# A change to a kernel

A Trainium2 kernel in Tile. Each change is traced through the code before it is run; then its result is given, and at the end why.

## The inputs

From the reference program:

~~~python
D_MODEL = 2048
BATCH = 1
SEQ = 256
DEPTH = 2
GRID_W = 64
CTX_LEN = 256
D_MIX = D_MODEL
SGU_WIDTH = D_MIX // 2
SGU_GROUPS = 8
SGU_GROUP_DIM = SGU_WIDTH // SGU_GROUPS
CHUNK = 128
ATTN_WIDTH = D_MIX - SGU_WIDTH
HEAD_DIM = 128
N_Q_HEADS = ATTN_WIDTH // HEAD_DIM
N_KV_HEADS = 2
KV_WIDTH = N_KV_HEADS * HEAD_DIM
Q_BLOCK = 128
ROPE_THETA = 10000.0
EPS = 1e-6
SPLIT_POINTS = (
    SGU_WIDTH,
    2 * SGU_WIDTH,
    3 * SGU_WIDTH,
    3 * SGU_WIDTH + ATTN_WIDTH,
    3 * SGU_WIDTH + ATTN_WIDTH + KV_WIDTH,
    3 * SGU_WIDTH + ATTN_WIDTH + 2 * KV_WIDTH,
)
KV_START = SPLIT_POINTS[3]
KV_END = SPLIT_POINTS[5]
D_IN = SPLIT_POINTS[5] + ATTN_WIDTH
kernel_name = "hybrid_sgu_gqa_prefix_dit_block"
_drawn_inputs = setup_inputs
def setup_inputs(seed: int = 0) -> dict:
    key = jax.random.key(seed)
    ks = jax.random.split(key, 16)
    f32 = jnp.float32
    nrm = lambda k, shape: jax.random.normal(k, shape, f32)
    return {
        "x": nrm(ks[0], (BATCH, SEQ, D_MODEL)),
        "c": nrm(ks[1], (BATCH, D_MODEL)),
        "ctx": nrm(ks[2], (BATCH, CTX_LEN, D_MODEL)),
        "c_ctx": nrm(ks[3], (D_MODEL,)),
        "norm_w": 1.0 + 0.02 * nrm(ks[4], (DEPTH, D_MODEL)),
        "w_mod": 0.5 * D_MODEL ** -0.5 * nrm(ks[5], (DEPTH, D_MODEL, 3 * D_MODEL)),
        "b_mod": 0.01 * nrm(ks[6], (DEPTH, 3 * D_MODEL)),
        "w_in": D_MODEL ** -0.5 * nrm(ks[7], (DEPTH, D_MODEL, D_IN)),
        "w_sgu": CHUNK ** -0.5 * nrm(ks[8], (DEPTH, SGU_GROUPS, CHUNK, CHUNK)),
        "b_sgu": 1.0 + 0.02 * nrm(ks[9], (DEPTH, SGU_GROUPS, CHUNK)),
        "v_norm_w": 1.0 + 0.02 * nrm(ks[10], (DEPTH, SGU_GROUPS, SGU_GROUP_DIM)),
        "q_norm_w": 1.0 + 0.02 * nrm(ks[11], (DEPTH, HEAD_DIM)),
        "k_norm_w": 1.0 + 0.02 * nrm(ks[12], (DEPTH, HEAD_DIM)),
        "w_out": D_MIX ** -0.5 * nrm(ks[13], (DEPTH, D_MIX, D_MODEL)),
    }
def setup_inputs(seed=0):
    import zlib
    import numpy as np
    out = dict(_drawn_inputs(seed))
    spreads = {}
    factors = {'ctx': 5.516,
     'norm_w': 8.0,
     'b_mod': 6.729,
     'b_sgu': 8.0,
     'v_norm_w': 8.0,
     'q_norm_w': 8.0,
     'k_norm_w': 8.0}
    for name, (base, spread) in spreads.items():
        noise = np.random.default_rng([zlib.crc32(name.encode()), seed]).standard_normal(out[name].shape)
        drawn = base * np.exp(spread * noise) if base else spread * noise
        out[name] = __import__('jax').numpy.asarray(drawn.astype(out[name].dtype))
    for name, factor in factors.items():
        out[name] = (out[name] * factor).astype(out[name].dtype)
    return out
~~~

## The kernel

This version passes the check below. Parts that the changes do not touch are left out, as marked.

~~~python
from contextlib import ExitStack
import concourse.bass as bass
import concourse.tile as tile
from concourse import mybir
from concourse._compat import with_exitstack
F32 = mybir.dt.float32
F32R = mybir.dt.float32r
AF = mybir.ActivationFunctionType
ALU = mybir.AluOpType
AX = mybir.AxisListType
PSUM = bass.MemoryType.PSUM
P = 128
D = 2048
KT = D // P
SEQ = 256
CTX = 256
NTOK = SEQ + CTX
D_IN = 5632
EPS = 1e-6
HD = 128
# ... lines 21 to 30 stand in the diff
def mixer_kernel(ctx: ExitStack, tc: tile.TileContext, a, out):
    nc = tc.nc
    V, S, G, T = nc.vector, nc.scalar, nc.gpsimd, nc.tensor
    cp = ctx.enter_context(tc.tile_pool(name="const", bufs=1))
    u8 = ctx.enter_context(tc.tile_pool(name="u8", bufs=13))
    rawp = ctx.enter_context(tc.tile_pool(name="rawp", bufs=1))
    hlp = ctx.enter_context(tc.tile_pool(name="hlp", bufs=3))
    sp = ctx.enter_context(tc.tile_pool(name="small", bufs=2))
    accp = ctx.enter_context(tc.tile_pool(name="accp", bufs=4, space=PSUM))
    modp = ctx.enter_context(tc.tile_pool(name="modp", bufs=1, space=PSUM))
    msp = ctx.enter_context(tc.tile_pool(name="msp", bufs=3, space=PSUM))
    ctx.enter_context(tc.manual_schedule(engines={getattr(mybir.EngineType, e) for e in ("PE", "SP", "DVE", "Activation")}))
    cnt = [0]
    def nm(s):
        cnt[0] += 1
        return f"{s}_{cnt[0]}"
    def big(shape, dt=F32, s="big"):
        return u8.tile(shape, dt, tag="u8", name=nm(s))
    def ptile(shape, dt, s="pt"):
        return u8.tile(shape, dt, tag="pt", name=nm(s), bufs=2)
    def misc(s="ms"):
        return msp.tile([P, 512], F32, tag="ms", name=nm(s))
    def const(shape, s, dt=F32):
        return cp.tile(shape, dt, tag=s, name=nm(s))
    def small(shape, tag, dt=F32, bufs=None):
# ... lines 56 to 71 stand in the diff
    G.dma_start(out=sel, in_=a["sel"])
    ones = const([P, P], "ones")
    V.memset(ones, 1.0)
    nhalf = const([P, 16], "nhalf")
    V.memset(nhalf, -0.5)
# ... lines 77 to 82 stand in the diff
        L = {"l": l}
        bm = const([P, 3 * KT], f"bm{l}")
        nc.sync.dma_start(out=bm, in_=a["bmt"][l])
# ... lines 86 to 107 stand in the diff
            V.tensor_tensor(out=C, in0=cs[:, 0], in1=wb, op=ALU.mult)
            ws4 = view(w, "p (x h d) -> p x h d", x=2, h=2)
            for h in range(2):
                for n in range(NLAT):
                    V.tensor_tensor(
# ... lines 113 to 162 stand in the diff
        ks = slice(kt0, kt0 + n)
        V.tensor_tensor(out=L["B"][:, ks], in0=shift, in1=bc_s(L["bm"], kt0, n, 2), op=ALU.add)
        V.tensor_tensor(out=L["A"][:, ks], in0=scale, in1=bc_s(L["b1"], kt0, n, 2), op=ALU.add)
        V.tensor_tensor(out=L["A"][:, ks], in0=L["A"][:, ks], in1=bc_s(L["nw"], kt0, n, 2), op=ALU.mult)
    def mod_task(row0, ng, ns, pace, finish):
# ... lines 168 to 204 stand in the diff
                t[1] -= 1
                continue
            try:
                t[1] = (next(t[0]) or 1) - 1
            except StopIteration:
                tasks.remove(t)
    def three(ps, lh, rh, first, last):
        (lhi, llo), (rhi, rlo) = lh, rh
        T.matmul(ps, lhi, rhi, start=first, stop=False)
        T.matmul(ps, lhi, rlo, start=False, stop=False)
        T.matmul(ps, llo, rhi, start=False, stop=last)
    class Job:
        def __init__(self, W, col0, kind, n, operand, evac, order=(0, 1, 2, 3), pre=None, post=None):
            self.W, self.col0, self.kind, self.n = W, col0, kind, n
            self.operand, self.evac, self.order = operand, evac, order
            self.pre, self.post = pre, post
            self.ps = {}
        def units(self, i, pc):
            kt0 = 4 * self.order[i // 2] + 2 * (i % 2)
# ... lines 224 to 227 left out
                        self.ps[tt] = accp.tile([P, 512], F32, tag="acc", name=nm("acc"))
# ... lines 229 to 235 left out
            for fb in range(4):
                if first:
                    self.ps[fb] = accp.tile([P, 512], F32, tag="acc", name=nm("acc"))
                ps = self.ps[fb][:, :self.n]
                fs = slice(fb * P, (fb + 1) * P)
                for k in range(2):
                    three(ps, (pc[0][:, k, fs], pc[1][:, k, fs]), self.operand(kt0 + k),
                          first and k == 0, last and k == 1)
                if last:
# ... lines 245 to 264 stand in the diff
                j, i = self.seq[n]
                if i == 0 and j.pre:
                    j.pre()
                for _ in j.units(i, self.pcs[n]):
                    tick()
                if i == 7 and j.post:
                    j.post()
    def rstd_of(ss, n, mean_n):
        r = small([P, 16], "rs", bufs=12)[:, :n]
        V.tensor_scalar(out=r, in0=ss, scalar1=1.0 / mean_n, scalar2=EPS, op0=ALU.mult, op1=ALU.add)
        G.tensor_tensor(out=r, in0=r, in1=nhalf[:, :n], op=ALU.pow)
        return r
    def bc_last(ap, n, w):
        return view(ap, "p (h o) -> p h o", o=1).broadcast_to([P, n, w])
# ... lines 279 to 294 stand in the diff
        qv = view(q, "p h (x e d) -> p h x e d", x=2, e=2)
        Sv = view(L["S" + key][:, tt], "p (o x e d) -> p o x e d", o=1, x=2, e=2)
# ... lines 297 to 302 stand in the diff
        S.copy(hi, ps)
# ... lines 304 to 353 stand in the diff
            vc = slice(hf * HD, (hf + 1) * HD)
            for c in range(nkt):
                kt_ = k0 // P + c
# ... lines 357 to 411 stand in the diff
        G.dma_start(out=ws, in_=a["wst"][l][:, 4 * hf:4 * hf + 4, :])
        bs = const([P, 4, P], "bs")
        load_bc(view(bs, "p g t -> p (g t)"), view(a["b_sgu"][l, 4 * hf:4 * hf + 4], "g t -> (g t)"))
# ... lines 415 to 426 stand in the diff
                op0=ALU.mult, op1=ALU.add)
            yield 1
    def rows_diag(p1, nt):
        r = rstd_of(p1[:, :nt], nt, D)
        dg = t2([P, 512], "dg")
        for t in range(nt):
            V.tensor_scalar(out=dg[:, t * P:(t + 1) * P], in0=ident, scalar1=r[:, t:t + 1], scalar2=None,
                            op0=ALU.mult)
        return dg
    def rows_bc(dg, nt):
        pb = misc("rsb")
        for t in range(nt):
            ts = slice(t * P, (t + 1) * P)
            T.matmul(pb[:, ts], ones, dg[:, ts], start=True, stop=True)
        return pb[:, :nt * P]
    def rstd_rows(sums, n):
        nt = n // P
        p1 = misc("rs1")
        for t in range(nt):
            T.matmul(p1[:, t:t + 1], sums[:, t * P:(t + 1) * P], ones[:, 0:1], start=True, stop=True)
        return rows_bc(rows_diag(p1, nt), nt)
# ... lines 448 to 528 stand in the diff
        ts = slice(tt * P, (tt + 1) * P)
# ... lines 530 to 537 stand in the diff
        def post():
            spawn(sgu_task(L0, S2[hf], hf, NT))
        return Job(w0, VS0 + 512 * hf, "tok", range(NT), lhs0,
                   lambda tt, ps: sgu_v(L0, S2[hf], hf, NT)(tt, ps), pre=pre, post=post)
    def new_mix(g, mk=big):
        MIX[g] = [mk([P, 4, NTOK], F32R, s=n_) for n_ in ("mh", "ml")]
    def gate_job0(col0, func, buf, g=None, mk=big, pre=None, post=None):
# ... lines 545 to 550 left out
    def mix_task(g, buf, wait):
        yield wait
        new_mix(g)
        for fb in range(4):
            to_mix(buf, MIX[g], fb)
            yield 1
    def mix0(kt, ts=slice(0, NTOK)):
        hi, lo = MIX[kt // 4]
        return hi[:, kt % 4, ts], lo[:, kt % 4, ts]
# ... lines 560 to 566 stand in the diff
                G.dma_start(out=x1[s][i], in_=view(a["xT"][8 * i * P:(8 * i + 8) * P, ts], "(k p) t -> p k t", p=P))
    def resid(L, kt, s, ps):
        xs = x1[s][kt // 8][:, kt % 8, :]
# ... lines 570 to 582 stand in the diff
        gate_job0(U0, GELU, lambda: S2[0]),
        gate_job0(ZA0, SILU, lambda: S2[0]),
        gate_job0(ZB0, SILU, lambda: qa0[0], 2, ptile),
        gate_job0(ZB0 + 512, SILU, lambda: qa0[1], 3),
        sgu_job0(1),
        gate_job0(U0 + 512, GELU, lambda: S2[1]),
# ... lines 589 to 592 left out
    h1 = [None, None]
    qkv1 = {}
    def rhs1(kt):
        return h1[0][kt // 8][:, kt % 8, :], h1[0][2 + kt // 8][:, kt % 8, :]
    def lhs1(kt, tt):
        hh = h1[tt // NLAT]
        ts = slice((tt % NLAT) * P, (tt % NLAT + 1) * P)
        return hh[kt // 8][:, kt % 8, ts], hh[2 + kt // 8][:, kt % 8, ts]
    def q_job1(hf):
        def pre():
            if hf == 0:
                qkv1["q"] = big([P, 2, NLAT, 4, P], s="qa")
        def ev(tt, ps):
            S.copy(view(qkv1["q"][:, hf, tt], "p h d -> p (h d)"), ps)
        return Job(w1, Q0 + 512 * hf, "tok", LAT, lhs1, ev, pre=pre)
    done1, S3, MX = [], [], {}
    def kv_pre1():
# ... lines 610 to 616 stand in the diff
                S3.append(big([P, 2, NLAT, 4, P], s="s2"))
        def post():
            spawn(sgu_task(L1, S3[0][:, hf], hf, NLAT))
        return Job(w1, VS0 + 512 * hf, "tok", LAT, lhs1,
                   lambda tt, ps: sgu_v(L1, S3[0][:, hf], hf, NLAT)(tt, ps), pre=pre, post=post)
    def gate_job1(col0, func, buf, g=None):
        def ev(fb, ps):
            if g is not None and fb == 0:
                assert g < 2 or done1
                t_ = big([P, 2, 4, SEQ], F32R, s="mx")
                MX[g] = (t_[:, 0], t_[:, 1])
            gate_evac(func, buf(), SEQ, None if g is None else MX[g])(fb, ps)
        return Job(w1, col0, "feat", SEQ, rhs1, ev)
    def mix1(kt):
        return MX[kt // 4][0][:, kt % 4, :], MX[kt // 4][1][:, kt % 4, :]
# ... lines 632 to 638 stand in the diff
    for hf in range(2):
        jobs += [sgu_job1(hf), gate_job1(U0 + 512 * hf, GELU, lambda hf=hf: S3[0][:, hf]),
                 gate_job1(ZA0 + 512 * hf, SILU, lambda hf=hf: S3[0][:, hf], hf)]
# ... lines 642 to 647 stand in the diff
    def last_unit(n, s, ts):
        _, i = st.seq[n]
        kt0 = 4 * (2, 3, 0, 1)[i // 2] + 2 * (i % 2)
        pc = st.pcs[n]
        for fb in range(4):
            o_ = pl[s][fb // 2][:, (fb % 2) * SEQ:(fb % 2 + 1) * SEQ]
            fs = slice(fb * P, (fb + 1) * P)
            for k in range(2):
                three(o_, (pc[0][:, k, fs], pc[1][:, k, fs]), mix0(kt0 + k, ts),
                      i == 0 and k == 0 and fb % 2 == 0, i == 7 and k == 1 and fb % 2 == 1)
            if fb % 2:
# ... lines 659 to 685 stand in the diff
        for s, ts in both:
            last_unit(n, s, ts)
    for s, ts in both:
        for n in range(n3 + 8 - NHELD, n3 + 8):
            st.ahead(n, None if s else n3 + 8)
            last_unit(n, s, ts)
        spawn(next_task(s))
# ... lines 693 to 699 stand in the diff
    x, c, ctx, c_ctx = f("x"), f("c"), f("ctx"), f("c_ctx")
    per_part = lambda v, n: np.ascontiguousarray(v.reshape(v.shape[0], n, P).transpose(0, 2, 1))
    ar = {}
    ar["xT"] = np.ascontiguousarray(np.concatenate([x.reshape(SEQ, D), ctx.reshape(CTX, D)], axis=0).T)
    ar["cc"] = np.ascontiguousarray(np.stack([c.reshape(KT, P).T, c_ctx.reshape(KT, P).T], axis=-1))
    ar["w_in"], ar["w_out"] = f("w_in"), f("w_out")
# ... lines 706 to 718 left out
    sel = np.zeros((P, 2), np.float32)
# ... lines 720 to 747 left out
~~~

## The check

Each version is built for the chip and then run in the instruction-level simulator with its race detector on. The run must end, and the outputs must be finite and agree with the reference within bounds. A version can fail by a data race, a semaphore race, a deadlock, NaN or inf, wrong values, a read of memory that it has not written, or a refusal by the build. The simulator fills memory that was never written with NaN and refuses most reads of bytes that still belong to an earlier tile. Tile gives a tile its slot at its first write; tiles of one tag take their slots in the order in which the code first writes them, while other ready work may be reordered; a deadlock over slots is found when the kernel is built.

## Change 1, to the kernel above

~~~diff
--- before.py
+++ after.py
@@ -21,10 +21,11 @@
 NLAT = SEQ // P
 NT = NTOK // P
 NHELD = 3
-PACES = ((2, 2), (1, 2), (2, 3))
-RAWS = {"raww": 4, "rawm": 2}
-WAVE = [{2: (0,), 5: (1,), 8: (2,), 11: (3,), 12: (4,)}, {0: (0,), 3: (1,), 5: (2,), 7: (3,), 9: (4,)},
-        {0: (0,), 2: (1,), 4: (2,), 6: (3,), 7: (4,)}]
+LOOK = 3
+WAVE = ((0, 2, 4, 6), 8, 9)
+AHEAD = {"raww": 3, "rawm": 3}
+MOD_PACE = ((2, 2), (2, 1), (4, 4))
+HEAD_PACE = ((1, 1, 1), (2, 1, 2))
 LAT = (0, 1)
 CTXT = (2, 3)
 @with_exitstack
@@ -56,16 +57,11 @@
         kw = {} if bufs is None else {"bufs": bufs}
         return sp.tile(shape, dt, tag=tag, name=nm(tag), **kw)
     def t2(shape, s, dt=F32):
-        return sp.tile(shape, dt, tag="t2", name=nm(s), bufs=5)
+        return sp.tile(shape, dt, tag="t2", name=nm(s), bufs=4)
     def view(ap, pat, **kw):
         return ap.rearrange(pat, **kw)
     cc = const([P, KT, 2], "cc")
     nc.sync.dma_start(out=cc, in_=a["cc"])
-    xT = []
-    for g in range(4):
-        t_ = big([P, 4, NTOK], s="xT")
-        nc.sync.dma_start(out=t_, in_=view(a["xT"][4 * g * P:(4 * g + 4) * P], "(k p) t -> p k t", p=P))
-        xT.append(t_)
     ident = const([P, P], "ident")
     G.dma_start(out=ident, in_=a["ident"])
     sel = const([P, 2], "sel")
@@ -77,6 +73,12 @@
     sc = view(small([P, 2, 512], "scb", bufs=1), "p s (k c) -> p (s k) c", c=64)[:, :, :32]
     V.memset(sc, 0.0)
     S.activation(sc[:, :, 0:2], cc, AF.Silu)
+    ccs = small([32, P], "ccs", bufs=1)
+    G.dma_start(out=ccs, in_=a["ccr"])
+    S.activation(ccs, ccs, AF.Silu)
+    drp = ctx.enter_context(tc.tile_pool(name="dram", bufs=1, space=bass.MemoryType.DRAM))
+    crow = drp.tile([32, P], F32, tag="crow", name="crow")
+    G.dma_start(out=crow, in_=ccs)
     def load_bc(dst, row):
         nc.sync.dma_start(out=dst, in_=row.partition_broadcast(P))
     def layer_consts(l):
@@ -86,22 +88,26 @@
         nw = const([P, KT], f"nw{l}")
         nc.sync.dma_start(out=nw, in_=a["nwt"][l])
         b1 = const([P, KT], f"b1{l}")
-        V.tensor_scalar(out=b1, in0=bm[:, KT:2 * KT], scalar1=1.0, scalar2=None, op0=ALU.add)
         L["bm"], L["nw"], L["b1"] = bm, nw, b1
         for key in "ABG":
             L[key] = const([P, KT, 2], f"mod{key}{l}")
         return L
-    def layer_consts2(l, L):
+    def layer_consts_done(L):
+        V.tensor_scalar(out=L["b1"], in0=L["bm"][:, KT:2 * KT], scalar1=1.0, scalar2=None, op0=ALU.add)
+    def consts_task(l, L):
         vn = const([P, 8], "vn")
         nc.sync.dma_start(out=vn, in_=a["vnt"][l])
         L["vn"] = vn
         cs = t2([P, 2, 2, HD], "cs")
         nc.sync.dma_start(out=cs, in_=a["cossin"])
-        for key, wname, scl in (("k", "k_norm_w", None), ("q", "q_norm_w", HD ** -0.5)):
+        ws = []
+        for key, wname in (("k", "k_norm_w"), ("q", "q_norm_w")):
             w = const([P, HD], "w" + key)
             load_bc(w, a[wname][l])
-            if scl is not None:
-                V.tensor_scalar(out=w, in0=w, scalar1=scl, scalar2=None, op0=ALU.mult)
+            ws.append(w)
+        yield 8
+        V.tensor_scalar(out=ws[1], in0=ws[1], scalar1=HD ** -0.5, scalar2=None, op0=ALU.mult)
+        for key, w in zip("kq", ws):
             C = const([P, NLAT, HD], "C" + key)
             Sn = const([P, NLAT, HD], "S" + key)
             wb = view(w, "p (o d) -> p o d", o=1).broadcast_to([P, NLAT, HD])
@@ -113,50 +119,53 @@
                         out=view(Sn[:, n], "p (x h d) -> p x h d", x=2, h=2)[:, :, h],
                         in0=view(cs[:, 1, n], "p (x h d) -> p x h d", x=2, h=2)[:, :, h],
                         in1=ws4[:, :, 1 - h], op=ALU.mult)
+                yield 1
             L["w" + key], L["C" + key], L["S" + key] = w, C, Sn
-    def raw2(tag, src):
-        r = rawp.tile([P, 2, 512], F32, tag=tag, name=nm(tag), bufs=RAWS[tag])
-        nc.sync.dma_start(out=r, in_=view(src, "(k p) n -> p k n", p=P))
+    def raw2(src):
+        r = rawp.tile([P, 2, 512], F32, tag="raw", name=nm("raw"), bufs=6)
+        if src is not None:
+            nc.sync.dma_start(out=r, in_=view(src, "(k p) n -> p k n", p=P))
         return r
-    def raw_piece(W, col0, h):
-        return raw2("raww", W[2 * h * P:(2 * h + 2) * P, col0:col0 + 512])
-    def split_piece(rs):
+    def split_piece(rs, at_once):
         n = rs.shape[1]
         hi = hlp.tile([P, 2, 512], F32R, tag="hi", name=nm("hi"))[:, :n]
         lo = hlp.tile([P, 2, 512], F32R, tag="lo", name=nm("lo"))[:, :n]
         S.copy(hi, rs)
-        V.tensor_tensor(out=lo, in0=rs, in1=hi.bitcast(F32), op=ALU.subtract)
+        def rest():
+            V.tensor_tensor(out=lo, in0=rs, in1=hi.bitcast(F32), op=ALU.subtract)
+        if at_once:
+            rest()
+        else:
+            later(0, rest)
         return hi, lo
-    def mod_items(L, kt0, n):
-        st = {}
-        wd = 2 * n * P
-        def load(g):
-            def f():
-                st[g] = [rawp.tile([P, 2, 512], F32, tag="raww", name=nm("raww"), bufs=RAWS["raww"]) for _ in range(2)]
-                for h in range(2):
-                    k0 = (4 * g + 2 * h) * P
-                    for o, c0 in ((0, kt0 * P), (n * P, D + kt0 * P)):
-                        nc.sync.dma_start(
-                            out=st[g][h][:, :, o:o + n * P],
-                            in_=view(a["w_mod0"][k0:k0 + 2 * P, c0:c0 + n * P], "(k p) n -> p k n", p=P))
-            return f
-        def compute(g):
-            def f():
-                if g == 0:
-                    st["ps"] = modp.tile([P, 512], F32, tag="mod", name=nm("mod"))
-                for j in range(4):
-                    T.matmul(st["ps"][32 * j:32 * j + 32, :wd], sc[:, 4 * g + j, :], st[g][j // 2][:, j % 2, :wd],
-                             start=(g == 0), stop=(g == 3))
-                if g == 3:
-                    st["part"] = t2([P, 512], "part")[:, :wd]
-                    V.tensor_copy(st["part"], st["ps"][:, :wd])
-            return f
-        def finish():
+    class ModItems:
+        def __init__(self, L, kt0, n):
+            self.L, self.kt0, self.n, self.wd, self.raw = L, kt0, n, 2 * n * P, {}
+        def load(self, g):
+            kt0, n = self.kt0, self.n
+            self.raw[g] = [raw2(None) for _ in range(2)]
+            for h in range(2):
+                k0 = (4 * g + 2 * h) * P
+                for o, c0 in ((0, kt0 * P), (n * P, D + kt0 * P)):
+                    nc.sync.dma_start(
+                        out=self.raw[g][h][:, :, o:o + n * P],
+                        in_=view(a["w_mod0"][k0:k0 + 2 * P, c0:c0 + n * P], "(k p) n -> p k n", p=P))
+        def compute(self, g):
+            wd = self.wd
+            if g == 0:
+                self.ps = modp.tile([P, 512], F32, tag="mod", name=nm("mod"))
+            for j in range(4):
+                T.matmul(self.ps[32 * j:32 * j + 32, :wd], sc[:, 4 * g + j, :], self.raw[g][j // 2][:, j % 2, :wd],
+                         start=(g == 0), stop=(g == 3))
+            if g == 3:
+                self.part = t2([P, 512], "part")[:, :wd]
+                V.tensor_copy(self.part, self.ps[:, :wd])
+        def finish(self):
+            n = self.n
             p2 = view(misc("ab")[:, 0:8], "p (j c) -> p j c", c=2)
             for j in range(2 * n):
-                T.matmul(p2[:, j, :], st["part"][:, j * P:(j + 1) * P], sel, start=True, stop=True)
-            mod_ab(L, p2[:, :n], p2[:, n:2 * n], kt0, n)
-        return [load(g) for g in range(4)], [compute(g) for g in range(4)], finish
+                T.matmul(p2[:, j, :], self.part[:, j * P:(j + 1) * P], sel, start=True, stop=True)
+            mod_ab(self.L, p2[:, :n], p2[:, n:2 * n], self.kt0, n)
     def bc_s(t_, o, n, ns):
         return view(t_[:, o:o + n], "p (j o) -> p j o", o=1).broadcast_to([P, n, ns])
     def mod_ab(L, shift, scale, kt0, n):
@@ -168,37 +177,41 @@
         part = small([P, 32, 2, 4], "mpart", bufs=1)
         junk = modp.tile([P, 512], F32, tag="mod", name=nm("junk"))
         seq = [(q, g) for q in range(4) for g in range(ng)]
-        def load(q, g):
-            r0 = row0 + 256 * g
-            return raw2("rawm", a["w_modt"][r0:r0 + 256, 512 * q:512 * q + 512])
         rs = []
         for i, (q, g) in enumerate(seq):
-            for j in range(len(rs), min(i + RAWS["rawm"], len(seq))):
-                rs.append(load(*seq[j]))
+            for j in range(len(rs), min(i + AHEAD["rawm"], len(seq))):
+                r0, q0 = row0 + 256 * seq[j][1], 512 * seq[j][0]
+                rs.append(raw2(a["w_modt"][r0:r0 + 256, q0:q0 + 512]))
             if g == 0:
                 scb = small([P, 2, 512], "scb", bufs=1)
-                G.dma_start(out=view(scb, "p s k -> p (s k)"), in_=a["ccr"][q].partition_broadcast(P))
-                S.activation(scb, scb, AF.Silu)
-                yield 4
+                G.dma_start(out=view(scb, "p s k -> p (s k)"),
+                            in_=view(crow[8 * q:8 * q + 8, :], "r k -> (r k)").partition_broadcast(P))
+                yield 5
             for b_ in range(2):
-                yield pace[b_]
                 for s_ in range(ns):
                     V.scalar_tensor_tensor(
                         out=junk, in0=rs[i][:, b_, :], scalar=1.0, in1=scb[:, s_, :], op0=ALU.mult, op1=ALU.mult,
                         accum_out=part[:, 2 * g + b_, s_, q:q + 1])
+                yield pace[b_]
         tot = small([P, 32, 2], "mtot", bufs=1)[:, :2 * ng, :ns]
         V.tensor_reduce(out=tot, in_=part[:, :2 * ng, :ns, :], axis=AX.X, op=ALU.add)
         finish(tot)
     def mod_gate(L, ns):
         return lambda tot: V.tensor_tensor(out=L["G"][:, :, 0:ns], in0=tot, in1=bc_s(L["bm"], 2 * KT, KT, ns),
                                            op=ALU.add)
-    def mod_rest(paces):
-        yield from mod_task(0, 8, 2, paces[0], mod_gate(L0, 2))
-        yield from mod_task(D, 16, 2, paces[1], lambda tot: mod_ab(L1, tot[:, :KT], tot[:, KT:], 0, KT))
-        yield from mod_task(3 * D, 8, 1, paces[2], mod_gate(L1, 1))
+    def mod_rest():
+        yield from mod_task(0, 8, 2, MOD_PACE[0], mod_gate(L0, 2))
+        yield from mod_task(D, 16, 2, MOD_PACE[1], lambda tot: mod_ab(L1, tot[:, :KT], tot[:, KT:], 0, KT))
+        yield from mod_task(3 * D, 8, 1, MOD_PACE[2], mod_gate(L1, 1))
     tasks = []
     def spawn(gen, wait=0):
         tasks.append([gen, wait])
+    def later(k, f):
+        def once():
+            f()
+            return
+            yield
+        spawn(once(), k)
     def tick():
         for t in list(tasks):
             if t[1] > 0:
@@ -245,20 +258,23 @@
                     self.evac(fb, ps)
                 if self.n == NTOK or fb % 2:
                     yield
-    LOOK = 2
     class Stream:
         def __init__(self, jobs):
-            self.jobs = jobs
             self.seq = [(j, i) for j in jobs for i in range(8)]
             self.raw, self.pcs, self.nr, self.ns = {}, {}, 0, 0
+        def load_to(self, n):
+            while self.nr < min(n, len(self.seq)):
+                j, i = self.seq[self.nr]
+                k0 = (4 * j.order[i // 2] + 2 * (i % 2)) * P
+                self.raw[self.nr] = raw2(j.W[k0:k0 + 2 * P, j.col0:j.col0 + 512])
+                self.nr += 1
+        def split_to(self, n, at_once=False):
+            while self.ns < min(n, len(self.seq)):
+                self.pcs[self.ns] = split_piece(self.raw[self.ns], at_once)
+                self.ns += 1
         def ahead(self, n, top=None):
-            while self.ns < min(n + LOOK + 1, top or len(self.seq)):
-                while self.nr < min(self.ns + RAWS["raww"], len(self.seq)):
-                    j, i = self.seq[self.nr]
-                    self.raw[self.nr] = raw_piece(j.W, j.col0, 2 * j.order[i // 2] + i % 2)
-                    self.nr += 1
-                self.pcs[self.ns] = split_piece(self.raw[self.ns])
-                self.ns += 1
+            self.split_to(min(n + LOOK, top or len(self.seq)))
+            self.load_to(self.ns + AHEAD["raww"])
         def run(self, first, last):
             for n in range(first, last):
                 self.ahead(n)
@@ -279,16 +295,19 @@
     def head_norm(q, n):
         sq = t2([P, 512], "sq")[:, :n * HD]
         S.activation(view(sq, "p (h d) -> p h d", h=n), q, AF.Square)
+        yield 1
         ss = small([P, 16], "ss", bufs=12)[:, :n]
         V.tensor_reduce(out=ss, in_=view(sq, "p (h d) -> p h d", h=n), axis=AX.X, op=ALU.add)
         r = rstd_of(ss, n, HD)
+        yield 1
         V.tensor_tensor(out=q, in0=q, in1=bc_last(r, n, HD), op=ALU.mult)
     def norm_rope(L, key, q, n, tt):
-        head_norm(q, n)
+        yield from head_norm(q, n)
         if tt >= NLAT:
             wb = view(L["w" + key], "p (o d) -> p o d", o=1).broadcast_to([P, n, HD])
             V.tensor_tensor(out=q, in0=q, in1=wb, op=ALU.mult)
             return
+        yield 1
         C = view(L["C" + key][:, tt], "p (o d) -> p o d", o=1).broadcast_to([P, n, HD])
         tm = t2([P, 512], "sq")[:, :n * HD]
         t2v = view(tm, "p (h x e d) -> p h x e d", h=n, x=2, e=2)
@@ -297,6 +316,7 @@
         for e in range(2):
             V.tensor_tensor(out=t2v[:, :, :, e], in0=qv[:, :, :, 1 - e],
                             in1=Sv[:, :, :, e].broadcast_to([P, n, 2, 32]), op=ALU.mult)
+        yield 1
         V.tensor_tensor(out=q, in0=q, in1=C, op=ALU.mult)
         V.tensor_tensor(out=q, in0=q, in1=view(tm, "p (h d) -> p h d", h=n), op=ALU.add)
     def evac_split(hi, lo, ps):
@@ -304,50 +324,59 @@
         V.tensor_tensor(out=lo, in0=ps, in1=hi.bitcast(F32), op=ALU.subtract)
     def attention_task(L, kv, qa, units, done, pace):
         kT = big([P, 2, 2, NTOK], F32R, s="kT")
+        vs = big([P, 2, NT, 256], F32R, s="vs")
         kh = [view(kv[:, tt, 0:256], "p (h d) -> p h d", h=2) for tt in range(NT)]
-        for tt in range(NT):
-            norm_rope(L, "k", kh[tt], 2, tt)
-            yield 2
-        vs = big([P, 2, NT, 256], F32R, s="vs")
-        for tt in range(NT):
+        ready, nk = set(), []
+        def key(tt):
+            S.copy(vs[:, 0, tt], kv[:, tt, 256:])
+            yield from norm_rope(L, "k", kh[tt], 2, tt)
+            V.tensor_tensor(out=vs[:, 1, tt], in0=kv[:, tt, 256:], in1=vs[:, 0, tt].bitcast(F32), op=ALU.subtract)
+            yield 1
             ps = misc("kt")
             for h in range(2):
                 T.transpose(out=ps[:, h * P:(h + 1) * P], in_=kh[tt][:, h, :], identity=ident)
+            yield 1
             ts = slice(tt * P, (tt + 1) * P)
             evac_split(kT[:, 0, :, ts], kT[:, 1, :, ts], view(ps[:, :256], "p (h d) -> p h d", h=2))
-            evac_split(vs[:, 0, tt], vs[:, 1, tt], kv[:, tt, 256:])
-            if tt == 0:
-                norm_rope(L, "q", qa[units[0][0]][:, units[0][1]], 4, units[0][1])
+            nk.append(tt)
+        def query(u):
+            hf, tt = u
+            yield from norm_rope(L, "q", qa[hf][:, tt], 4, tt)
+            ready.add(u)
+        for tt in range(NT):
+            spawn(key(tt))
             yield 1
+        for u in units[:2]:
+            spawn(query(u))
+            yield 2
         pairs = [(hf, tt, pr) for hf, tt in units for pr in range(2)]
-        def queries(hf, tt, pr):
+        heads = [(p_, i) for p_ in pairs for i in range(2)]
+        def turn_queries(hf, tt, pr):
+            assert (hf, tt) in ready
             ps = misc("qt")
             for i in range(2):
                 T.transpose(out=ps[:, i * P:(i + 1) * P], in_=qa[hf][:, tt, 2 * pr + i, :], identity=ident)
             qT = [small([P, 2, P], f"qT{i}", F32R) for i in range(2)]
-            evac_split(qT[0], qT[1], view(ps[:, :256], "p (h d) -> p h d", h=2))
-            return qT
+            return ps, qT
         def keys(tt):
             k0 = 0 if tt < NLAT else SEQ
             return k0, NTOK - k0, (NTOK - k0) // P
         def scores(hf, tt, qT, i):
-            k0, nk, _ = keys(tt)
-            s_ = misc("s")[:, :nk]
+            k0, n, _ = keys(tt)
+            s_ = misc("s")[:, :n]
             three(s_, (qT[0][:, i], qT[1][:, i]), (kT[:, 0, hf, k0:], kT[:, 1, hf, k0:]), True, True)
             nmx = small([P, 1], "nmx", bufs=4)
             V.tensor_reduce(out=nmx, in_=s_, axis=AX.X, op=ALU.max, negate=True)
-            p_ = small([P, 512], "p")[:, :nk]
+            p_ = small([P, 512], "p")[:, :n]
             sm = small([P, 1], "sm", bufs=4)
             S.activation(p_, s_, AF.Exp, bias=nmx, accum_out=sm)
-            V.reciprocal(sm, sm)
-            V.tensor_scalar(out=p_, in0=p_, scalar1=sm, scalar2=None, op0=ALU.mult)
-            return p_
-        def turn(tt, p_, pt, i):
-            _, nk, nkt = keys(tt)
-            tp = misc("tp")
+            return p_, sm
+        def turn(tt, p_):
+            _, n, nkt = keys(tt)
+            tp = misc("tp")[:, :n]
             for c in range(nkt):
                 T.transpose(out=tp[:, c * P:(c + 1) * P], in_=p_[:, c * P:(c + 1) * P], identity=ident)
-            evac_split(pt[:, 0, :nkt, i, :], pt[:, 1, :nkt, i, :], view(tp[:, :nk], "p (c q) -> p c q", c=nkt))
+            return view(tp, "p (c q) -> p c q", c=nkt)
         def values(hf, tt, pr, pt):
             k0, _, nkt = keys(tt)
             o = misc("o")
@@ -357,55 +386,71 @@
                 three(o[:, :256], (vs[:, 0, kt_, vc], vs[:, 1, kt_, vc]),
                       (view(pt[:, 0, c], "p h q -> p (h q)"), view(pt[:, 1, c], "p h q -> p (h q)")),
                       c == 0, c == nkt - 1)
-            S.copy(qa[hf][:, tt, 2 * pr:2 * pr + 2, :], view(o[:, :256], "p (h q) -> p h q", h=2))
+            def out_():
+                S.copy(qa[hf][:, tt, 2 * pr:2 * pr + 2, :], view(o[:, :256], "p (h q) -> p h q", h=2))
+                if (hf, tt, pr) == pairs[-1]:
+                    done.append(True)
+            later(0, out_)
+        while len(nk) < NT or units[0] not in ready:
+            yield 1
+        ps, qT = turn_queries(*pairs[0])
         yield 1
-        qT = queries(*pairs[0])
-        yield 2
-        prev = None
-        for n, (hf, tt, pr) in enumerate(pairs):
-            pt = ptile([P, 2, 4, 2, P], F32R)
-            p0 = scores(hf, tt, qT, 0)
-            if pr == 0 and n + 2 < len(pairs):
-                nh, nt_, _ = pairs[n + 2]
-                norm_rope(L, "q", qa[nh][:, nt_], 4, nt_)
+        evac_split(qT[0], qT[1], view(ps[:, :256], "p (h d) -> p h d", h=2))
+        yield 1
+        nq = tp = None
+        for j in range(len(heads) + 1):
+            if tp is not None:
+                (_, tt_, _), i_ = heads[j - 1]
+                n_ = keys(tt_)[2]
+                evac_split(pt[:, 0, :n_, i_, :], pt[:, 1, :n_, i_, :], tp)
+            if j < len(heads):
+                pair, i = heads[j]
+                hf, tt, pr = pair
+                p_, sm = scores(hf, tt, qT, i)
+                if i == 0 and pr == 0 and (hf, tt) != units[0]:
+                    u = units.index((hf, tt)) + 1
+                    if u < len(units):
+                        spawn(query(units[u]))
             yield pace[0]
-            if prev:
-                turn(*prev[1])
+            if j and heads[j - 1][1] == 1:
+                values(*heads[j - 1][0], pt)
+            if j == len(heads):
+                break
+            V.reciprocal(sm, sm)
+            V.tensor_scalar(out=p_, in0=p_, scalar1=sm, scalar2=None, op0=ALU.mult)
+            if i == 1 and j + 1 < len(heads):
+                nq = turn_queries(*heads[j + 1][0])
             yield pace[1]
-            p1 = scores(hf, tt, qT, 1)
-            if n + 1 < len(pairs):
-                qT = queries(*pairs[n + 1])
+            if i == 0:
+                pt = ptile([P, 2, 4, 2, P], F32R)
+            tp = turn(tt, p_)
+            if nq is not None:
+                qT, ps = nq[1], nq[0]
+                evac_split(qT[0], qT[1], view(ps[:, :256], "p (h d) -> p h d", h=2))
+                nq = None
             yield pace[2]
-            turn(tt, p0, pt, 0)
-            if prev:
-                values(*prev[0])
-            yield pace[3]
-            prev = ((hf, tt, pr, pt), (tt, p1, pt, 1))
-        yield 1
-        turn(*prev[1])
-        yield 2
-        values(*prev[0])
-        done.append(True)
     def gate_evac(func, buf, ntok, mix=None):
         def f(fb, ps):
             t_ = t2([P, 512], "act")[:, :ntok]
             S.activation(t_, ps, func)
             b = buf[:, :, fb, :]
-            V.tensor_tensor(out=b, in0=b, in1=view(t_, "p (n q) -> p n q", q=P), op=ALU.mult)
-            if mix is not None:
-                to_mix(buf, mix, fb)
+            def mul():
+                V.tensor_tensor(out=b, in0=b, in1=view(t_, "p (n q) -> p n q", q=P), op=ALU.mult)
+                if mix is not None:
+                    later(0, lambda: to_mix(buf, mix, fb))
+            later(0, mul)
         return f
     def to_mix(buf, mix, fb):
         b = buf[:, :, fb, :]
         h_ = view(mix[0][:, fb], "p (n q) -> p n q", q=P)
         S.copy(h_, b)
-        V.tensor_tensor(out=view(mix[1][:, fb], "p (n q) -> p n q", q=P), in0=b, in1=h_.bitcast(F32),
-                        op=ALU.subtract)
+        later(0, lambda: V.tensor_tensor(out=view(mix[1][:, fb], "p (n q) -> p n q", q=P), in0=b,
+                                         in1=h_.bitcast(F32), op=ALU.subtract))
     def sgu_v(L, buf, hf, nt):
         def f(tt, ps):
             b = buf[:, tt]
             S.activation(b, view(ps, "p (g d) -> p g d", g=4), AF.Gelu_apprx_tanh)
-            head_norm(b, 4)
+            spawn(head_norm(b, 4))
         return f
     def sgu_consts(l, hf):
         ws = const([P, 4, P], "ws")
@@ -415,12 +460,13 @@
         return ws, bs
     def sgu_task(L, buf, hf, nt):
         ws, bs = sgu_consts(L["l"], hf)
-        yield 5
+        yield 6
         for g in range(4):
             gg = 4 * hf + g
             ps = misc("sg")[:, :nt * P]
             for tt in range(nt):
                 T.matmul(ps[:, tt * P:(tt + 1) * P], buf[:, tt, g, :], ws[:, g, :], start=True, stop=True)
+            yield 1
             V.scalar_tensor_tensor(
                 out=buf[:, :, g, :], in0=view(ps, "p (n q) -> p n q", q=P), scalar=L["vn"][:, gg:gg + 1],
                 in1=view(bs[:, g, :], "p (o q) -> p o q", o=1).broadcast_to([P, nt, P]),
@@ -448,81 +494,138 @@
     def add_square(acc, xs, first):
         if first:
             S.activation(acc, xs, AF.Square)
-            return
+            return lambda: None
         q_ = t2([P, 512], "q2")[:, :xs.shape[-1]]
         S.activation(q_, xs, AF.Square)
-        V.tensor_tensor(out=acc, in0=acc, in1=q_, op=ALU.add)
+        return lambda: V.tensor_tensor(out=acc, in0=acc, in1=q_, op=ALU.add)
     def modulate(L, kt, stream, xs, rb, hi, lo):
         sl = slice(stream, stream + 1)
         t_ = t2([P, 512], "hm")[:, :xs.shape[-1]]
         V.scalar_tensor_tensor(out=t_, in0=xs, scalar=L["A"][:, kt, sl], in1=rb, op0=ALU.mult, op1=ALU.mult)
         S.activation(hi, t_, AF.Identity, bias=L["B"][:, kt, sl])
-        V.scalar_tensor_tensor(out=lo, in0=t_, scalar=L["B"][:, kt, sl], in1=hi.bitcast(F32),
-                               op0=ALU.add, op1=ALU.subtract)
+        return lambda: V.scalar_tensor_tensor(out=lo, in0=t_, scalar=L["B"][:, kt, sl], in1=hi.bitcast(F32),
+                                              op0=ALU.add, op1=ALU.subtract)
     U0, VS0, ZA0, Q0, KV0, ZB0 = 0, 1024, 2048, 3072, 4096, 4608
     LATS, CTXS = slice(0, SEQ), slice(SEQ, NTOK)
     L0 = layer_consts(0)
     GROUPS = [(0,), (1,)] + [(k, k + 1) for k in range(2, KT, 2)]
-    mods = [mod_items(L0, g[0], len(g)) for g in GROUPS]
-    for g in range(3):
-        mods[0][0][g]()
-    sums0 = t2([P, 512], "sums")
+    mods = [ModItems(L0, g[0], len(g)) for g in GROUPS]
+    mseq = [(m, g) for m in mods for g in range(4)]
+    mpos = [0]
+    def mod_load():
+        if mpos[0] < len(mseq):
+            m, g = mseq[mpos[0]]
+            m.load(g)
+            mpos[0] += 1
+    def mod_step(m, g):
+        m.compute(g)
+        mod_load()
+    xT = []
+    def load_xT(g):
+        t_ = big([P, 4, NTOK], s="xT")
+        nc.sync.dma_start(out=t_, in_=view(a["xT"][4 * g * P:(4 * g + 4) * P], "(k p) t -> p k t", p=P))
+        xT.append(t_)
+    for g in range(4):
+        load_xT(g)
+    mod_load()
+    mod_load()
+    sums0 = small([P, 512], "sums", bufs=1)
+    add = lambda: None
     for kt in range(KT):
-        add_square(sums0, xT[kt // 4][:, kt % 4, :], kt == 0)
-    rb0 = t2([P, 512], "rb")
-    S.copy(rb0, rstd_rows(sums0, NTOK))
-    for g in range(4):
-        if g == 3:
-            mods[0][0][g]()
-        mods[0][1][g]()
-    mods[0][2]()
+        nxt = add_square(sums0, xT[kt // 4][:, kt % 4, :], kt == 0)
+        add()
+        add = nxt
+    add()
+    layer_consts_done(L0)
     H = [None] * KT
     kv0 = big([P, NT, 512], s="kv")
     qa0 = [big([P, NT, 4, P], s="qa") for _ in range(2)]
     dst0 = [(KV0, kv0)] + [(Q0 + 512 * i, view(qa0[i], "p n h d -> p n (h d)")) for i in range(2)]
-    hg = None
-    for gi, grp in enumerate(GROUPS):
-        n = len(grp)
-        for kt in grp:
+    wraw, wpcs = {}, {}
+    def load_w(gi, ci):
+        if gi < len(GROUPS):
+            k0, n = GROUPS[gi][0] * P, len(GROUPS[gi])
+            if ci == 0:
+                wraw[gi] = big([P, 4, 512], s="raw")
+            r = raw2(None) if ci == 2 else wraw[gi][:, 2 * ci:2 * ci + 2, :]
+            wraw[gi, ci] = r[:, :n, :]
+            nc.sync.dma_start(out=r[:, :n, :], in_=view(a["w_in"][0, k0:k0 + n * P, dst0[ci][0]:dst0[ci][0] + 512],
+                                                        "(k p) n -> p k n", p=P))
+    def split_w(gi, ci, at_once=False):
+        if gi < len(GROUPS):
+            wpcs[gi, ci] = split_piece(wraw[gi, ci], at_once)
+    def rows_h(gi):
+        if gi == len(GROUPS):
+            return []
+        for kt in GROUPS[gi]:
             if kt % 4 == 0:
-                hg = (big([P, 4, NTOK], F32R, s="hh"), big([P, 4, NTOK], F32R, s="hl"))
+                hg[:] = [big([P, 4, NTOK], F32R, s="hh"), big([P, 4, NTOK], F32R, s="hl")]
             H[kt] = (hg[0][:, kt % 4, :], hg[1][:, kt % 4, :])
-            for s, ts in ((0, LATS), (1, CTXS)):
-                modulate(L0, kt, s, xT[kt // 4][:, kt % 4, ts], rb0[:, ts], H[kt][0][:, ts], H[kt][1][:, ts])
-        pcs = []
-        r = big([P, 4, 512], s="raw")
-        for ci, (c0, _) in enumerate(dst0):
-            if ci == 2:
-                r = rawp.tile([P, 2, 512], F32, tag="rawm", name=nm("rawm"), bufs=RAWS["rawm"])
-            rs = r[:, 2 * (ci % 2):2 * (ci % 2) + n, :]
-            nc.sync.dma_start(
-                out=rs, in_=view(a["w_in"][0, grp[0] * P:(grp[0] + n) * P, c0:c0 + 512], "(k p) n -> p k n", p=P))
-            pcs.append(split_piece(rs))
-        nxt = mods[gi + 1] if gi + 1 < len(GROUPS) else None
-        if nxt:
-            for f in nxt[0]:
-                f()
-        sched = WAVE[min(gi, len(WAVE) - 1)]
-        for u in range(3 * NT + 1):
-            if nxt:
-                for f in sched.get(u, ()):
-                    (nxt[2] if f == 4 else nxt[1][f])()
-            if u == 3 * NT:
-                break
-            ci, tt = divmod(u, NT)
-            dst = dst0[ci][1]
-            ps = accp.tile([P, 512], F32, tag="acc", name=nm("acc"))
-            ts = slice(tt * P, (tt + 1) * P)
-            for kk, kt in enumerate(grp):
-                three(ps, (H[kt][0][:, ts], H[kt][1][:, ts]), (pcs[ci][0][:, kk, :], pcs[ci][1][:, kk, :]),
-                      kk == 0, kk == n - 1)
+        def step(s, ts):
+            rest = [modulate(L0, kt, s, xT[kt // 4][:, kt % 4, ts], rb0[:, ts], H[kt][0][:, ts], H[kt][1][:, ts])
+                    for kt in GROUPS[gi]]
+            later(0, lambda: [f() for f in rest])
+        return [lambda: step(0, LATS), lambda: step(1, CTXS)]
+    hg = []
+    for ci in range(3):
+        load_w(0, ci)
+    rb0 = small([P, 512], "rb", bufs=1)
+    mod_step(mods[0], 0)
+    mod_step(mods[0], 1)
+    S.copy(rb0, rstd_rows(sums0, NTOK))
+    mod_step(mods[0], 2)
+    mod_step(mods[0], 3)
+    mods[0].finish()
+    for f in rows_h(0):
+        f()
+    split_w(0, 0)
+    tick()
+    split_w(0, 1, True)
+    def group_unit(gi, ci, tt):
+        grp = GROUPS[gi]
+        dst = dst0[ci][1]
+        ps = accp.tile([P, 512], F32, tag="acc", name=nm("acc"))
+        ts = slice(tt * P, (tt + 1) * P)
+        pc = wpcs[gi, ci]
+        for kk, kt in enumerate(grp):
+            three(ps, (H[kt][0][:, ts], H[kt][1][:, ts]), (pc[0][:, kk, :], pc[1][:, kk, :]),
+                  kk == 0, kk == len(grp) - 1)
+        if gi == 0:
+            later(0, lambda: S.copy(dst[:, tt], ps))
+        else:
+            later(0, lambda: V.tensor_tensor(out=dst[:, tt], in0=ps, in1=dst[:, tt], op=ALU.add))
+    def run_groups():
+        for gi in range(len(GROUPS)):
+            nxt = mods[gi + 1] if gi + 1 < len(GROUPS) else None
+            make = []
+            for u in range(3 * NT):
+                if nxt and u in WAVE[0]:
+                    mod_step(nxt, WAVE[0].index(u))
+                if nxt and u == WAVE[1]:
+                    nxt.finish()
+                    make = rows_h(gi + 1)
+                if make and u >= WAVE[2]:
+                    make.pop(0)()
+                if u in (1, 3, 5):
+                    load_w(gi + 1, u // 2)
+                if u in (1, 5, 9):
+                    split_w(gi + (u > 4), (2, 0, 1)[u // 4])
+                if not nxt:
+                    if u == 1:
+                        st.load_to(4)
+                    if u in (5, 9):
+                        st.split_to(u // 4)
+                    if u == 6:
+                        spawn(attention_task(L0, kv0, qa0, [(hf, tt) for hf in range(2) for tt in range(NT)], done0,
+                                             HEAD_PACE[0]))
+                group_unit(gi, *divmod(u, NT))
+                tick()
             if gi == 0:
-                S.copy(dst[:, tt], ps)
-            else:
-                V.tensor_tensor(out=dst[:, tt], in0=ps, in1=dst[:, tt], op=ALU.add)
-        if gi == 2:
-            layer_consts2(0, L0)
-            L1 = layer_consts(1)
+                spawn(consts_task(0, L0))
+                L1.update(layer_consts(1))
+            if gi == 2:
+                layer_consts_done(L1)
+    L1 = {}
     def rhs0(kt):
         return H[kt]
     def lhs0(kt, tt):
@@ -530,8 +633,6 @@
         return H[kt][0][:, ts], H[kt][1][:, ts]
     w0 = a["w_in"][0]
     S2, MIX, done0 = [None, None], {}, []
-    spawn(attention_task(L0, kv0, qa0, [(hf, tt) for hf in range(2) for tt in range(NT)], done0, (1, 1, 1, 2)))
-    spawn(mod_rest(PACES))
     def sgu_job0(hf):
         def pre():
             S2[hf] = big([P, NT, 4, P], s="s2")
@@ -560,7 +661,7 @@
     x1 = [[None, None], [None, None]]
     sums1 = []
     def load_x1():
-        sums1.append(view(t2([P, 512], "sums1"), "p (s t) -> p s t", s=2))
+        sums1.append(view(small([P, 512], "sums", bufs=1), "p (s t) -> p s t", s=2))
         for s, ts in ((0, LATS), (1, CTXS)):
             for i in range(2):
                 x1[s][i] = big([P, 8, SEQ], s="x1")
@@ -570,13 +671,14 @@
         V.scalar_tensor_tensor(out=xs, in0=ps, scalar=L["G"][:, kt, s:s + 1], in1=xs, op0=ALU.mult, op1=ALU.add)
         return xs
     def resid_sq(kt, s, ps):
-        add_square(sums1[0][:, s], resid(L0, kt, s, ps), kt == 0)
+        xs = resid(L0, kt, s, ps)
+        later(0, lambda: later(0, add_square(sums1[0][:, s], xs, kt == 0)))
     def out_job0(cn):
         def ev(fb, ps):
             for s, ts in ((0, LATS), (1, CTXS)):
                 resid_sq(4 * cn + fb, s, ps[:, ts])
         return Job(a["w_out"][0], 512 * cn, "feat", NTOK, mix0, ev, order=(2, 3, 0, 1),
-                   post=(lambda: layer_consts2(1, L1)) if cn == 0 else None)
+                   post=(lambda: spawn(consts_task(1, L1))) if cn == 0 else None)
     GELU, SILU = AF.Gelu_apprx_tanh, AF.Silu
     jobs = [
         sgu_job0(0),
@@ -610,7 +712,7 @@
         qkv1["kv"] = big([P, NT, 512], s="kv")
     def kv_post1():
         q = qkv1["q"]
-        spawn(attention_task(L1, qkv1["kv"], [q[:, 0], q[:, 1]], [(hf, tt) for hf in range(2) for tt in LAT], done1, (2, 1, 2, 3)))
+        spawn(attention_task(L1, qkv1["kv"], [q[:, 0], q[:, 1]], [(hf, tt) for hf in range(2) for tt in LAT], done1, HEAD_PACE[1]))
     def sgu_job1(hf):
         def pre():
             if hf == 0:
@@ -632,7 +734,8 @@
     def out_job1(cn):
         def ev(fb, ps):
             kt = 4 * cn + fb
-            nc.sync.dma_start(out=out[kt * P:(kt + 1) * P, :], in_=resid(L1, kt, 0, ps))
+            xs = resid(L1, kt, 0, ps)
+            later(0, lambda: nc.sync.dma_start(out=out[kt * P:(kt + 1) * P, :], in_=xs))
         return Job(a["w_out"][1], 512 * cn, "feat", SEQ, mix1, ev)
     jobs += [q_job1(0), q_job1(1), Job(w1, KV0, "tok", range(NT), lhs1,
                                       lambda tt, ps: S.copy(qkv1["kv"][:, tt], ps), pre=kv_pre1, post=kv_post1)]
@@ -642,6 +745,8 @@
     jobs += [gate_job1(ZB0 + 512 * hf, SILU, lambda hf=hf: qkv1["q"][:, hf], 2 + hf) for hf in range(2)]
     jobs += [out_job1(cn) for cn in range(4)]
     st = Stream(jobs)
+    run_groups()
+    spawn(mod_rest())
     n3 = 8 * 11
     st.run(0, n3)
     pl = [[accp.tile([P, 512], F32, tag="acc", name=nm("acc")) for _ in range(2)] for _ in range(2)]
@@ -659,27 +764,35 @@
                 tick()
     def next_task(s):
         if s:
-            yield 8
+            yield 6
         for fb in range(4):
             resid_sq(12 + fb, s, pl[s][fb // 2][:, (fb % 2) * SEQ:(fb % 2 + 1) * SEQ])
-        yield 6 if s else 2
+        yield 4
         p1 = misc("rs1")
         for t in range(NLAT):
             T.matmul(p1[:, t:t + 1], sums1[0][:, s, t * P:(t + 1) * P], ones[:, 0:1], start=True, stop=True)
+        yield 1
         dg = rows_diag(p1, NLAT)
-        yield 2
-        rb = t2([P, 512], "rb1")[:, :SEQ]
+        yield 1
+        if s == 0:
+            rb1.append(small([P, 512], "rb", bufs=1))
+        rb = rb1[0][:, s * SEQ:(s + 1) * SEQ]
         S.copy(rb, rows_bc(dg, NLAT))
         hs = [None] * 4
-        h1[s] = hs
+        rest = lambda: None
         for kt in range(KT):
             if kt % 8 == 0:
                 hs[kt // 8] = big([P, 8, SEQ], F32R, s="h1")
                 hs[2 + kt // 8] = big([P, 8, SEQ], F32R, s="h1")
-            modulate(L1, kt, s, x1[s][kt // 8][:, kt % 8, :], rb, hs[kt // 8][:, kt % 8, :],
-                     hs[2 + kt // 8][:, kt % 8, :])
+            nxt = modulate(L1, kt, s, x1[s][kt // 8][:, kt % 8, :], rb, hs[kt // 8][:, kt % 8, :],
+                           hs[2 + kt // 8][:, kt % 8, :])
+            rest()
+            rest = nxt
             if kt > 1:
+                h1[s] = hs
                 yield 1
+        rest()
+    rb1 = []
     both = ((0, LATS), (1, CTXS))
     for n in range(n3, n3 + 8 - NHELD):
         st.ahead(n)
@@ -693,7 +806,8 @@
     while h1[0] is None:
         tick()
     st.run(n3 + 8, len(st.seq))
-    assert not tasks
+    while tasks:
+        tick()
 def _layout(inputs):
     import numpy as np
     f = lambda k: np.ascontiguousarray(inputs[k])
~~~

### Trace

1. The hunks, in order.
 - Constants: `LOOK = 3`, `AHEAD`, `MOD_PACE`, `HEAD_PACE`, a new `WAVE`.
 - `t2`: `bufs=5` becomes `bufs=4` (2 KiB slots). The xT loads move down.
 - `ccs` and a DRAM tile `crow` are added.
 - `layer_consts2` becomes the generator `consts_task`; `b1` moves to `layer_consts_done`.
 - Tags `raww` (4) and `rawm` (2) become one tag `raw` (6). The `lo` half of a split is deferred by `later`.
 - `ModItems` replaces `mod_items`. `mod_task` reads `crow`.
 - `Stream` gets `load_to` and `split_to`.
 - `head_norm`, `norm_rope` and attention become finer generators.
 - Gate, mix, residual and square work is deferred by ticks.
 - The group loop becomes `run_groups`, called after `st` exists.
 - `sums` and `rb` move from `t2` to `small` with `bufs=1`.
 - `next_task` gets new waits and a lagging `rest`. The final assert becomes a drain loop.

2. SBUF space per partition, in bytes.
 - u8: 13·8192 + 2·8192 = 122880. raw: 6·4096 = 24576. hi/lo: 6·4096 = 24576. t2: 4·2048 = 8192.
 - small: rs 768, ss 768, scb 4096, ccs 512, mpart 1024, mtot 256, qT 4096, nmx 128, p 4096, sm 128, sums 2048, rb 2048, giving 19968.
 - const: cc 128, ident 512, sel 32, ones 512, nhalf 64, bm 384, nw 128, b1 128, A/B/G 768, vn 32, w 1024, C 2048, S 2048, ws 2048, bs 2048, giving 11904.
 - The total is 212096. The Trainium skill's SBUF page leaves about 208 KiB = 212992 after the descriptor scratch, so about 900 bytes remain. PSUM stays at 4+1+3 = 8 banks.

3. `crow`: does `mod_task` read rows that are written? `ccs` is loaded from `a["ccr"]`, passes through Silu, then goes to `crow[32,128]` by `G.dma_start(out=crow, in_=ccs)`. Quarter q reads rows 8q..8q+7, which is 1024 values = 2·512 for `scb`. All 32 rows are covered, and Tile tracks the dependency. The layout of `ccr` is in lines left out.

4. Group loop: are hi/lo slots (3) and splits in time? `split_w` runs (gi,2) at u=1, (gi+1,0) at u=5, (gi+1,1) at u=9. Piece (gi+1,0) replaces (gi,0), last used at u=3; (gi+1,1) replaces (gi,1), last used at u=7; (gi+1,2) replaces (gi,2), last used at u=11. Each `lo` is issued at the tick of its own u, before its first matmul. In raw, mod pieces hold 4 tiles plus one w piece, 5 of 6.

5. u8 slots. In group 0: xT 4, H 2, kv 1, qa 2, wraw 1 = 10. When kt=12 is first written (gi=6, u=9): xT 1, H 8, kv 1, qa 2, wraw 1 = 13, since xT[2] was last read in gi=5. At gi=8, wraw and xT are gone, and kT and vs bring the count back to 13 once both are written. S2[0] needs a 14th, but kv0 is released by the keys a few stream ticks in, long before unit 7 of the first job writes S2.

6. `raw` in the stream: 3 loaded stream pieces, one awaiting its `lo`, and mod tiles i and i+1 fill 6. The load of i+2 waits on the pending `lo`. The vector work in front of that `lo` reads only tile i, already loaded, so SP merely waits.

7. Attention timing, layer 0: the heads start about 5 ticks into the stream and take 32·3 = 96 ticks. The ZB0 job evacuates near tick 124, if a token unit yields once per `tt` (that line is left out). Layer 1: 16·5 = 80 ticks after about 12, against `assert g < 2 or done1` near 110. Both fit under that reading.

8. `next_task` and the four `t2` slots. Let T1 be the first tick after `spawn(next_task(0))`. Three held units for s=1, each with two ticks, take T1..T6; then `spawn(next_task(1))`.
 - Task 0: T1 does `resid_sq` four times and `yield 4`. T5 is the p1 matmul, T6 `rows_diag`, T7 `rb` and kt 0, 1, 2. From then on kt runs at tick kt+5, ending with kt=15 at T20.
 - Are its sums complete at T5? Residuals at T1, squares at T2, adds at T3, so yes.
 - Task 1: T7 hits `yield 6`, which stores 5; T8..T12 count down; T13 does four `resid_sq`. Each spawns `later(0, lambda: later(0, add_square(...)))`. At T14 the four outer lambdas run, and each evaluates `add_square`: `q_ = t2(...)` and `S.activation(q_, xs, AF.Square)`. The four adds that read q2 are only spawned, to run at T15.

9. Is another `t2` tile live at T14? Task 0 stands earlier in `tasks` and does kt=9: `nxt = modulate(...)` writes hm(9), `rest()` issues lo(8), then `rest = nxt`. So lo(9) is still to come when task 0 yields. Code order of first writes is hm(9), q2#1, q2#2, q2#3, q2#4: five live tiles against `bufs=4`. q2#4 on the scalar engine must wait for one of the others.

10. What frees a slot? At T15 task 0 runs first: `modulate(L1, 10, ...)` begins with the vector write of hm(10), a new `t2` tile behind q2#4 in tag order. Only afterwards does `rest()` issue lo(9), and the q2 adds come later in the tick, also on the vector engine. `manual_schedule` names DVE and Activation, so that queue keeps code order, and the Trainium skill's engine page calls the scalar and vector queues strict FIFO.
 - hm(10) waits for a release.
 - hm(9) is released by lo(9), behind hm(10) on DVE.
 - q2#1..#3 are released by their adds, also behind hm(10).
 - q2#4 holds no slot until one of those frees.
 This is a cycle. Could the exact tick save it? Task 0 modulates in every tick from T7 to T20, always leaving one hm pending, and task 1's squares fall at T14, well inside. At T2, for s=0, no hm is live and four q2 fit.

11. The remaining places. `h1[s] = hs` is set with lo(0) and lo(1) issued; unit i of `q_job1` needs kt 2i and 2i+1, and two ticks per unit keep lo through 2i+1. `rb` and `sums` with `bufs=1` have their layer 0 readers far behind. `while tasks: tick()` drains whatever tasks are still left.

12. Weighing: space is tight but adds up, and the group, raw and attention schedules close as far as printed lines show. The `t2` cycle at kt=9/10 of stream 0 against the four squares of stream 1 holds on every schedule that keeps DVE in code order. The forecast is a deadlock over `t2` slots, found at build.

Verdict before the run: it deadlocks (chance of passing: 8 in 100).

### Result

The version deadlocked.

~~~text
DeadlockException: Deadlock detected!
Tile ws_1646_9019 (needed by I-9020, InstDMACopy from kernel.py::457) is waiting for a slot of tag 'ws' of pool 'const' (bufs=1); all of that tag's slots are held by ws_1455_7980.
Tile scb_1364_7514 (needed by I-7515, InstDMACopy from kernel.py::187) is waiting for a slot of tag 'scb' of pool 'small' (bufs=1); all of that tag's slots are held by scb_1213_6575.
Tile q2_1273_7048 (needed by I-7049, InstActivation from kernel.py::499) is waiting for a slot of tag 't2' of pool 'small' (bufs=4); all of that tag's slots are held by hm_1269_7038, q2_1270_7042, q2_1271_7044, q2_1272_7046.
Tile raw_1277_7068 (needed by I-7069, InstDMACopy from kernel.py::127) is waiting for a slot of tag 'raw' of pool 'rawp' (bufs=6); all of that tag's slots are held by raw_1223_6754, raw_1231_6876, raw_1255_6969, raw_1260_6995, raw_1261_7003, raw_1268_7030.
If the tiles on a line above must be live at the same time, raise bufs= for their tag or give some of them another tag.
  line 858, in kernel: with tile.TileContext(nc, schedule_with_timeline_sim=True) as tc:
~~~

## Trying a fix

Steps 8 to 10 found this: `q2_1273_7048` is the fourth square, and the four `t2` slots are held by `hm_1269_7038` and three squares. The waits on `ws`, `scb` and `raw` have their own lines. This repair spaces stream 1's squares; even a fifth slot exceeds step 2's space.

~~~diff
--- before.py
+++ after.py
@@ -768,4 +768,6 @@
         for fb in range(4):
             resid_sq(12 + fb, s, pl[s][fb // 2][:, (fb % 2) * SEQ:(fb % 2 + 1) * SEQ])
+            if s:
+                yield 1
         yield 4
         p1 = misc("rs1")
~~~

Stream 1's residuals now fall at T13 to T16, its squares at T14 to T17 and its adds at T15 to T18, so at most two `hm` and two `q2` tiles meet. The matmul into `p1` moves from T17 to T21, after the last add, and kt=15 to T36. The key and value job likely starts near T39, so `h1[1]` is still in time. A later `t2` or `raw` fault in layer 1 could remain hidden. Chance of passing: 79 in 100.

The patched version read memory that it had not written, or went out of bounds.

~~~text
RuntimeError: Attempt to read data for sbuf tensor modG1_105_413 (id: 92) accessed memory that's uninitialized
~~~

### A second try, on top of the first

The slot fault is gone, and one that it hid shows. `modG1` is `L["G"]` of layer 1, unwritten when `resid(L1, kt, 0, ps)` reads it. Only the last `mod_task` of `mod_rest` writes it. By the yields, the three tasks take 32·4 + 20 = 148, 64·3 + 20 = 212 and 32·8 + 20 = 276 ticks, 636 in all. The stream likely gives 11·32 + 33 ticks in layer 0, then 192 before `out_job1(0)` and about 15 to its first evacuation, some 592; the ticks per token unit rest on a left-out line. `MOD_PACE[2] = (4, 4)` is the fault, where `PACES` had (2, 3). The write must precede that read in code; `while tasks` drains too late. The other two entries meet their readers, with `mod_ab` near 360 against 385.

~~~diff
--- before.py
+++ after.py
@@ -25,5 +25,5 @@
 WAVE = ((0, 2, 4, 6), 8, 9)
 AHEAD = {"raww": 3, "rawm": 3}
-MOD_PACE = ((2, 2), (2, 1), (4, 4))
+MOD_PACE = ((2, 2), (2, 1), (2, 3))
 HEAD_PACE = ((1, 1, 1), (2, 1, 2))
 LAT = (0, 1)
~~~

With (2, 3) the last task takes 32·5 + 20 = 180 ticks, so `mod_rest` ends near 540, about 50 ticks before the first read of `modG1` near 592. Space stays the same. The `raw` loads meet the layer 1 stream more often, but less densely than under (2, 1), which the build accepted beside layer 0. A new slot cycle there or wrong values in the output are the remaining risks, and look small. Chance of passing: 87 in 100.

The patched version passed the check.

The run confirms both patches together, in the check only, since the patched version was not run on a chip. They cure both faults and add no waits between instructions beyond those of the new order. Given up are stream 1's four squares in one tick, its matmul into `p1` at the old tick, and the (4, 4) pace. The tick totals guessed at left-out lines, and neither they nor the margin of about 50 ticks was measured.

## Why change 1 failed

Two rules decide the case. Tiles of one tag get their slots in the code order of their first writes, and `manual_schedule` keeps the code order of the vector and scalar engines. A first write that stands ahead of the releases it needs can therefore close a cycle.

In the kernel before the change, `add_square` issued its square and its add together, and `modulate` issued its `lo` right behind `hi`. No `t2` tile of either kind was pending when the next was written, and the tag had five slots.

The second fault follows from another rule. Tile derives the dependency of a read from the writes that stand before it in the code. A task advanced by ticks must therefore have issued its write before the code reaches the reader; a drain loop at the end adds the write too late. The shorter last entry of `PACES` protected that order. The old `assert not tasks` looked only at the end of the stream. By the second try's totals `mod_rest` ends near 636 and the stream near 641, so that assert might not have caught this write, which comes after the first read near 592.

On a chip. The build stops while the instructions are being ordered, so no program exists and nothing reaches a chip.

The trace in hindsight. Steps 8 to 10 decided the first fault, and the message shows the holders and the waiting tile that step 9 predicted. That the held tile is kt=9 is likely; the message prints no `kt`.

The second fault was outside the trace. Step 1 lists `MOD_PACE` and step 11 the drain loop, but no step adds up the ticks of `mod_rest` against the first reader of each result. The weighing in step 12 names the group, `raw` and attention schedules and leaves that one out.

The count 212096 of step 2 and the 13 slots of step 5 recount alike. Step 7 rests on a left-out line and an estimated start; the pass agrees with its outcome and does not measure its ticks.

To carry over. When work is deferred by ticks and a tag's `bufs` is cut, count per tick the tiles of that tag whose releasing instruction is still to be issued, adding up all tasks that run at once. Then see whether a later first write of the same tag stands ahead of those releases on their engine. When a task's pace changes, also add up its ticks to the end and compare them with the tick at which its result is first read.
